# A change to a kernel

A Trainium2 kernel in raw Bass. Each change is traced through the code before it is run; then its result is given, and at the end why.

## The inputs

From the reference program:

~~~python
D_MODEL = 1024
BATCH = 1
SEQ = 512
DEPTH = 2
CHUNK = 64
N_MIXERS = 2
N_A_LAYERS = (DEPTH + 1) // 2
N_B_LAYERS = DEPTH // 2
SGU_CHUNK = 2 * CHUNK
SGU_HALF = D_MODEL
SGU_GROUPS = 16
SGU_GROUP_DIM = SGU_HALF // SGU_GROUPS
RWKV_HEAD_DIM = 64
RWKV_HEADS = D_MODEL // RWKV_HEAD_DIM
DECAY_LORA = 64
AAA_LORA = 64
GATE_LORA = 160
GN_EPS = 64e-5
N_SHIFT_MIX = 6
FFN_DIM = 2816
CONV_WIDTH = 3
RMS_EPS = 1e-6
DEPTH_2 = 1
GRID_W = 64
WIN_H_MAX = 8
WIN_W = 16
ATTN_HEADS = 8
ATTN_HEAD_DIM = 64
ATTN_WIDTH = ATTN_HEADS * ATTN_HEAD_DIM
DN_HEADS = 4
DN_HEAD_DIM = 128
DN_WIDTH = DN_HEADS * DN_HEAD_DIM
DN_CONV = 5
DN_CHUNK = 64
D_MIX = ATTN_WIDTH + DN_WIDTH
IN_COLS = 3 * ATTN_WIDTH + 4 * DN_WIDTH + 4 * DN_HEADS
N_GROUPS = 8
EXPERTS_PER_GROUP = 8
N_EXPERTS = N_GROUPS * EXPERTS_PER_GROUP
TOP_K_IN_GROUP = 2
D_EXPERT = D_MODEL // 4
MOE_BLOCK = 256
EPS = 1e-6
_drawn_inputs = setup_inputs
def setup_inputs(seed=0):
    out = dict(first_inputs(seed))
    for name, value in second_inputs(seed + 1).items():
        if name != "x":
            out[name + "_2"] = value
    return out
def setup_inputs(seed=0):
    import zlib
    import numpy as np
    out = dict(_drawn_inputs(seed))
    spreads = {}
    factors = {'sgu_g_v': 3.198,
     'rwkv_w1': 8.0,
     'rwkv_w2': 8.0,
     'rwkv_a1': 8.0,
     'rwkv_a2': 8.0,
     'rwkv_ln_b': 2.775,
     'ln1_g_2': 3.812,
     'attn_q_norm_g_2': 7.062,
     'attn_k_norm_g_2': 7.128,
     'attn_out_norm_g_2': 15.359,
     'dn_out_norm_g_2': 7.665,
     'ln2_g_2': 4.716,
     'router_group_b_2': 22.301,
     'router_expert_b_2': 16.935}
    for name, (base, spread) in spreads.items():
        noise = np.random.default_rng([zlib.crc32(name.encode()), seed]).standard_normal(out[name].shape)
        drawn = base * np.exp(spread * noise) if base else spread * noise
        out[name] = __import__('jax').numpy.asarray(drawn.astype(out[name].dtype))
    for name, factor in factors.items():
        out[name] = (out[name] * factor).astype(out[name].dtype)
    return out
~~~

## The kernel

This version passes the check below. Parts that the changes do not touch are left out, as marked.

~~~python
from contextlib import ExitStack
import numpy as np
import concourse.bass as bass
from concourse import mybir
F32 = mybir.dt.float32
F32R = mybir.dt.float32r
I32 = mybir.dt.int32
BF16 = mybir.dt.bfloat16
ALU = mybir.AluOpType
ACT = mybir.ActivationFunctionType
AX = mybir.AxisListType
MUL, ADD, SUB, MAX, MIN = ALU.mult, ALU.add, ALU.subtract, ALU.max, ALU.min
S = 512
# ... lines 14 to 34 left out
def const_columns():
# ... lines 36 to 38 left out
    for name, n in (("ident", 128), ("ones", 128), ("blk", 128), ("i2", 64), ("up", 128), ("lo", 128), ("eye16", 256),
# ... lines 40 to 45 left out
def constants():
# ... lines 47 to 54 left out
    put("ident", np.eye(128))
# ... lines 56 to 82 left out
        self.board, self.engine, self.sem = board, engine, sem
# ... lines 84 to 140 left out
    def wait_ge(self, sem, value):
        if self.real and self.met.get(sem.num, 0) < value:
            self.met[sem.num] = value
            self.real.wait_ge(sem, value)
# ... lines 145 to 197 left out
class Kit:
# ... lines 199 to 202 left out
        self.ps = ctx.enter_context(nc.psum_tensor("ps", [128, 8, 512], F32))
# ... lines 204 to 224 left out
    def cst(self, name, n, k=0):
        at = self.c[name] + k
        return self.CST[:, at:at + n]
# ... lines 228 to 230 left out
    def mask(self, name, n):
        return self.cst(name, 64).rearrange("p (a j) -> p a j", a=1).to_broadcast([128, n, 64])
    def memory(self):
        self.CST, self.PRM, at = self.lay(FIRST, ("cst", [128, self.c["n"]]), ("prm", [128, self.pc["n"]]))
# ... lines 235 to 370 left out
        self.before = {}
# ... lines 372 to 399 left out
    def signals(self):
# ... lines 401 to 428 left out
        (self.w_low, self.x_low, self.sumsq, self.normed, self.dve_out, self.conv, self.dve_mix, self.dve_scale, self.dve_solve,
         self.dve_diag, self.dve_recur, self.dve_group, self.dve_attn, self.dve_delta, self.dve_route, self.dve_expert) = (
            s(x, "DVE") for x in ("w_low", "x_low", "sumsq", "normed", "dve_out", "conv", "dve_mix", "dve_scale", "dve_solve",
                                  "dve_diag", "dve_recur", "dve_group", "dve_attn", "dve_delta", "dve_route", "dve_expert"))
# ... lines 433 to 459 left out
def gemm_pe(K, e, name, stage, nm, x_high, x_low, mt=2, at=0, ready=None, begin=0, between=None):
    use = K.u[stage if begin == 0 else f"{stage}{begin}"] - begin
# ... lines 462 to 485 left out
    for ch in chunks:
# ... lines 487 to 519 left out
def norm_pe(K, e, stage):
# ... lines 521 to 524 left out
    e.matmul(K.ps[:, u % 8], K.cst("ones", 128), K.T[0], start=True, stop=True).then_inc(*K.norm_sum.mark(stage))
# ... lines 526 to 533 left out
def x_high_act(K, e, stage, k, x, token, high, free=()):
# ... lines 535 to 566 left out
def norm_in_place_dve(K, e, stage, gain, gk, free=()):
# ... lines 568 to 625 left out
def last_norms_pe(K, e):
    for stage, room in (("n_ln1", K.T[0]), ("n_fin", K.T[4])):
# ... lines 628 to 631 left out
        e.matmul(K.ps[:, u % 8], K.cst("ones", 128), room, start=True, stop=True).then_inc(*K.norm_sum.mark(stage))
# ... lines 633 to 655 left out
def sgu_sp(K, e):
# ... lines 657 to 663 left out
    e.dma_start(K.CST[:, :], A["consts"]).then_inc(*K.const_in.landing("consts"))
# ... lines 665 to 687 left out
def first_norms_pe(K, e):
# ... lines 689 to 691 left out
    for n in range(4):
        last = e.matmul(K.ps[:, u % 8, n:n + 1], K.T[0][:, 128 * n:128 * n + 128], K.cst("ones", 1), start=True, stop=True)
    last.then_inc(*K.norm_sum.mark("n_col"))
    u = K.u["n_mix0"]
    e.matmul(K.ps[:, u % 8], K.cst("ones", 128), K.T[0], start=True, stop=True).then_inc(*K.norm_sum.mark("n_mix0"))
# ... lines 697 to 735 left out
    e.activation(K.T[5], rows, ACT.Ln, bias=K.prm("eps"), scale=1.0 / D).then_inc(*K.rstd.mark("n_mix0", "ln"))
# ... lines 737 to 739 left out
    e.activation(K.T[5], K.T[5], ACT.Exp, scale=-0.5).then_inc(*K.rstd.mark("n_mix0", "r"))
    for ch in range(4):
# ... lines 742 to 782 left out
    for ch in range(4):
# ... lines 784 to 837 left out
    gemm_pe(K, e, up, up, 2, K.XHA, K.XLA, ready=f"open{l}", between=lambda K, e: norm_pe(K, e, f"n_ffn{l}"))
# ... lines 839 to 981 left out
def project_pe(K, e):
# ... lines 983 to 987 left out
    for j in range(KT):
# ... lines 989 to 992 left out
        e.matmul(K.ps[:, u % 8], K.cst("blk", 128), K.AR[:, 0, j], start=True, stop=True).then_inc(*K.gemm_sum.mark("kk", j))
# ... lines 994 to 1006 left out
    for m in range(0, KT, 2):
        gemm_pe(K, e, "rwkv_v", "turn5", 2, *pair_of(K, 5), begin=m)
        for j in (m, m + 1):
# ... lines 1010 to 1013 left out
            e.matmul(K.ps[:, u % 8], K.cst("blk", 128), bonus_room(K, j), start=True, stop=True).then_inc(*K.scale_sum.mark(j))
# ... lines 1015 to 1177 left out
def values_pe(K, e):
    e.wait_ge(*K.act_out("turn5", KT - 1))
    for i in range(8):
# ... lines 1181 to 1183 left out
        for q in range(4):
            last = e.transpose(K.ps[:, i % 4, 128 * q:128 * q + 128], K.VF[:, 4 * half + q, 128 * n:128 * n + 128], K.cst("ident", 128))
# ... lines 1186 to 1237 left out
def diagonal_pool(K, e, name, T, TT, n0, free):
# ... lines 1239 to 1243 left out
    e.tensor_copy(X[:, 0].rearrange("p i j -> p (i j)"), K.cst("eye16", 256)).then_inc(*K.pool_solve.mark(name, "eye"))
# ... lines 1245 to 1267 left out
    e.tensor_copy(X[:, 1], X[:, 0].rearrange("p i j -> p j i")).then_inc(*K.dve_diag.mark(name, "both"))
# ... lines 1269 to 1307 left out
def solve_pool(K, e, q):
# ... lines 1309 to 1318 left out
    e.tensor_copy(X[:, 0].rearrange("p i j -> p (i j)"), K.cst("eye16", 256)).then_inc(*K.pool_solve.mark(name, "eye"))
# ... lines 1320 to 1327 left out
    for i in range(2):
        for l in (4, 5):
            M = K.T[2 * i + l - 4].rearrange("p (a j) -> p a j", j=64)
            e.tensor_tensor(M, MT[:, 8 * i:8 * i + 8], K.cst("up", 64, 64 * (l - 4)).rearrange("p (a j) -> p a j", a=1).to_broadcast(
                [128, 8, 64]), MUL).then_inc(*K.pool_solve.mark(q, "masked", i, l))
def front_pe(K, e, q):
# ... lines 1334 to 1354 left out
    for c in range(2):
        for jl in range(2):
            b = take()
            for n in range(4):
                f = 128 * n + 64 * c
                for left, p in ((K.KB, 64 * c), (K.B, 64 - 64 * c)):
                    last = e.matmul(K.ps[p:p + 64, b, 128 * n:128 * n + 128], left[:, 2 * q + jl, f:f + 64], K.cst("ident", 128),
# ... lines 1362 to 1379 left out
def front_act(K, e, q):
# ... lines 1381 to 1404 left out
    if q == 3:
        e.wait_ge(*K.dve_recur(0, "rh", 7))
# ... lines 1407 to 1441 left out
        e.tensor_tensor(pr, FB[:, i:i + 1, js].to_broadcast([128, n, n]), X[:, 0, js, js].rearrange("p j c -> p c j"), MUL).then_inc(
            *K.dve_diag.mark(name, n, "product"))
        e.wait_ge(*K.dve_diag(name, n, "product"))
        e.tensor_reduce(X[:, 0, i, js], pr, AX.X, ADD).then_inc(*K.dve_diag.mark(name, n, "sum"))
        if n % 2 == 0:
            yield
    e.wait_ge(*K.dve_diag(name, 15, "sum"))
    e.tensor_copy(X[:, 1], X[:, 0].rearrange("p i j -> p j i")).then_inc(*K.dve_diag.mark(name, "both"))
    yield from nothing(5)
def back_pe(K, e, q):
    TT = set_of(K, q)["TT"]
    v = 0
    def take():
        nonlocal v
        for t in solve_emptied(K, f"b{q}", v):
            e.wait_ge(*t)
        v += 1
        return solve_bank(f"b{q}", v - 1)
    e.wait_ge(*K.inv_in[f"rw{q}"](f"rw{q}", 7, 1))
    for l in (4, 5):
        for i in range(2):
            b = take()
            o = K.ps[:, b].rearrange("p (a j) -> p a j", j=64)
            M = K.T[2 * i + l - 4].rearrange("p (a j) -> p a j", j=64)
            e.wait_ge(*K.pool_solve(q, "masked", i, l))
            if l == 5:
                e.wait_ge(*K.dve_solve(q, 4, i, "TT"))
            for a in range(8):
                for h in (0, 64):
                    last = e.matmul(o[h:h + 64, a], M[h:h + 64, a], K.TN[h:h + 64, 8 * i + a], start=True, stop=True)
            last.then_inc(*K.solve_sum.mark(q, l, i, "Z"))
            yield
        for i in range(2):
            e.wait_ge(*K.act_solve(q, l, i, "Z"))
            for name, left, right in (("T", TT, K.ZZ), ("TT", K.ZZ, TT)):
                if l == 5 and name == "T":
                    continue
                b = take()
                o = K.ps[:, b].rearrange("p (a j) -> p a j", j=64)
                for a in range(8):
                    for h in (0, 64):
                        last = e.matmul(o[h:h + 64, a], left[h:h + 64, 8 * i + a], right[h:h + 64, 8 * i + a], start=True, stop=True)
                last.then_inc(*K.solve_sum.mark(q, l, i, name))
                yield
    yield from nothing(2)
def back_act(K, e, q):
    for l in (4, 5):
        for i in range(2):
            v = (0 if l == 4 else 6) + i
            e.wait_ge(*K.solve_sum(q, l, i, "Z"))
            e.activation(K.ZZ[:, 8 * i:8 * i + 8], K.ps[:, solve_bank(f"b{q}", v)].rearrange("p (a j) -> p a j", j=64), ACT.Copy).then_inc(
                *K.act_solve.mark(q, l, i, "Z"))
            K.board.empty(("solve", SOLVE_AT[f"b{q}"] + v), K.act_solve(q, l, i, "Z"))
            yield
        yield from nothing(4)
def back_dve(K, e, q):
    TT = set_of(K, q)["TT"]
    for l in (4, 5):
        yield from nothing(2)
        for i in range(2):
            names = ("T", "TT") if l == 4 else ("TT",)
            yield from nothing(len(names) - 1)
            for k, name in enumerate(names):
                v = 2 + 2 * i + k if l == 4 else 8 + i
                e.wait_ge(*K.solve_sum(q, l, i, names[-1]))
                X = (K.TN if name == "T" else TT)[:, 8 * i:8 * i + 8]
                if l == 5:
                    e.wait_ge(*K.dve_solve(q, 4, i, "TT"))
                e.tensor_tensor(X, K.ps[:, solve_bank(f"b{q}", v)].rearrange("p (a j) -> p a j", j=64), X, ADD).then_inc(
                    *K.dve_solve.mark(q, l, i, name))
                K.board.empty(("solve", SOLVE_AT[f"b{q}"] + v), K.dve_solve(q, l, i, name))
            yield
    yield from nothing(2)
def abreast(*stretches):
    left = list(stretches)
    while left:
        for g in list(left):
            try:
                next(g)
            except StopIteration:
# ... lines 1522 to 1527 stand in the diff
    for t in K.board.all_at("recur", q):
        e.wait_ge(*t)
    e.wait_ge(*K.dve_solve(q, 5, 1, "TT"))
    e.wait_ge(*K.act_solve(q, "akv", 1))
    for ch in range(8):
        n, c = ch // 2, ch % 2
        P_ = slice(64 - 64 * c, 128 - 64 * c)
        f = 64 * ch
        e.wait_ge(*(K.dve_recur(q, "st", ch - 1) if ch else K.dve_recur(q, "zero")))
        for par in range(2):
            r = slice(64 * par, 64 * par + 64)
            for jl in range(2):
                j = 2 * q + jl
# ... lines 1541 to 1546 stand in the diff
            for jl in range(2):
                hl = 2 * jl + par
# ... lines 1549 to 1554 stand in the diff
        if ch:
            e.wait_ge(*K.dve_recur(q, "y", ch - 1))
        for par in range(2):
            r = slice(64 * par, 64 * par + 64)
            for jl in range(2):
                e.matmul(K.ps[r, 3, 64 * jl:64 * jl + 64], turned_keys(K, q, c)[:, n, 128 * jl + 64 * par:128 * jl + 64 * par + 64],
                         K.VU[:, c, par, jl], start=True, stop=True)
        for par in range(2):
            r = slice(64 * par, 64 * par + 64)
            for jl in range(2):
# ... lines 1565 to 1570 stand in the diff
    def values(ch):
        p = slice(64 * (ch % 2), 64 * (ch % 2) + 64)
        if ch > 1:
            e.wait_ge(*K.recur_sum(q, ch - 2, "s"))
        elif q:
            e.wait_ge(*K.recur_sum(q - 1, 7, "s"))
        e.activation(K.VU[p, ch % 2], K.VT[p, ch // 2, 256 * q:256 * q + 256].rearrange("p (j a v) -> p a j v", j=2, a=2),
                     ACT.Copy).then_inc(*K.act_recur.mark(q, "v", ch))
    for t in K.board.all_at("recur", q):
        e.wait_ge(*t)
    values(0)
    for ch in range(8):
        c = ch % 2
        P_ = slice(64 - 64 * c, 128 - 64 * c)
        if ch < 7:
            values(ch + 1)
        yield
        e.wait_ge(*K.recur_sum(q, ch, "u"))
        e.activation(K.VU[P_, c], K.ps[P_, 2, 0:256].rearrange("p (a j v) -> p a j v", a=2, j=2), ACT.Copy).then_inc(
            *K.act_recur.mark(q, "u", ch))
        yield
        yield
def recur_dve(K, e, q):
    z = set_of(K, q)
    K.board.point("DVE", "recur", q)
    for t in K.board.all_at("recur", q):
        e.wait_ge(*t)
    e.memset(K.ST[:, :, :], 0.0).then_inc(*K.dve_recur.mark(q, "zero"))
    for ch in range(8):
        n, c = ch // 2, ch % 2
        P_ = slice(64 - 64 * c, 128 - 64 * c)
        e.wait_ge(*K.recur_sum(q, ch, "a"))
        e.tensor_tensor(K.RH[P_], K.ps[P_, 0:2, 0:128].rearrange("p a (j v) -> p a j v", j=2),
                        z["AKV"][P_, n].rearrange("p (a j v) -> p a j v", a=2, j=2), ADD).then_inc(*K.dve_recur.mark(q, "rh", ch))
        if ch:
            e.wait_ge(*K.dve_recur(q, "y", ch - 1))
        for par in range(2):
            e.tensor_copy(K.Y1[64 * par:64 * par + 64], K.ps[64 * par:64 * par + 64, par, 256:384].rearrange("p (j v) -> p j v", j=2)).then_inc(
                *K.dve_recur.mark(q, "y1", ch, par))
        yield
        yield
        e.wait_ge(*K.recur_sum(q, ch, "s"))
        e.tensor_tensor(K.ST[:, :, :], K.ST[:, :, :], K.ps[:, 3, 0:128].rearrange("p (j v) -> p j v", j=2), ADD).then_inc(
            *K.dve_recur.mark(q, "sum", ch))
        e.wait_ge(*K.dve_recur(q, "sum", ch))
        e.tensor_tensor(K.ST[:, :, :], K.ST[:, :, :], K.PC[:, 2 * q:2 * q + 2, ch:ch + 1].to_broadcast([128, 2, 64]), MUL).then_inc(
            *K.dve_recur.mark(q, "st", ch))
        e.tensor_tensor(K.AR[:, 1, 2 * q:2 * q + 2, 64 * ch:64 * ch + 64], K.ps[:, 3, 128:256].rearrange("p (j v) -> p j v", j=2),
                        K.Y1[:, :, :], ADD).then_inc(*K.dve_recur.mark(q, "y", ch))
        yield
def group_bank(K, js, i):
    if 6 in js:
        return (K.u["late_groups"] + i) % 8
    return 4 + (i + (6 if 3 in js else 0)) % 4
def group_room(K, js, i):
    return K.T[i + (3 if 3 in js else 0)]
def group_emptied(K, js, i):
    g = i + (6 if 3 in js else 0)
    if 6 in js:
        return []
    if g < 4:
        return K.board.emptied(("solve", SOLVE_AT["end"] - 4 + g))
    first, i = EARLY_GROUPS[(g - 4) // 6], (g - 4) % 6
    return [K.dve_group(first[i], "centred") if i < 3 else K.act_group(first[i - 3], "ln")]
def group_pe(K, e, js):
    w = len(js)
    K.board.point("PE", "group", js[0])
    for i, j in enumerate(js):
        for t in group_emptied(K, js, i):
            e.wait_ge(*t)
        e.wait_ge(*K.dve_recur(j // 2, "y", 7))
        e.matmul(K.ps[:, group_bank(K, js, i)], K.cst("blk", 128), K.AR[:, 1, j], start=True, stop=True).then_inc(*K.group_sum.mark(j, "mean"))
    yield
    yield
    for i, j in enumerate(js):
        for t in group_emptied(K, js, w + i):
            e.wait_ge(*t)
        e.wait_ge(*K.act_group(j, "square"))
        e.matmul(K.ps[:, group_bank(K, js, w + i)], K.cst("blk", 128), group_room(K, js, i), start=True, stop=True).then_inc(
            *K.group_sum.mark(j, "var"))
# ... lines 1651 to 1872 left out
def squares_pe(K, e, name, of):
    for m in range(8):
# ... lines 1875 to 1878 left out
        e.matmul(K.ps[:, u % 8], K.cst(of, 128), square_room(K, name, m), start=True, stop=True).then_inc(*K.norm_sum.mark(name, m))
def layer2_pe(K, e):
# ... lines 1881 to 1891 left out
    for n in range(4):
        last = e.transpose(K.ps[:, u % 8, 16 * n:16 * n + 16], ab_room(K)[:, 128 * n:128 * n + 128], K.cst("ident", 128)[0:16, 0:16])
# ... lines 1894 to 1903 left out
    e.matmul(K.ps[:, b, 0:16], K.cst("cumf", 128), GG[:, 0:16], start=True, stop=True)
    e.matmul(K.ps[:, b, 16:32], K.cst("cumb", 128), GG[:, 16:32], start=True, stop=True)
    e.matmul(K.ps[:, b, 32:64], K.cst("blk", 128), GG, start=True, stop=True)
    e.matmul(K.ps[:, b, 64:96], K.cst("half", 128), GG, start=True, stop=True)
    e.matmul(K.ps[:, b, 96:128], K.cst("half", 128, 128), GG, start=True, stop=True).then_inc(*K.delta_sum.mark("decay"))
# ... lines 1909 to 2107 left out
def inside_pe(K, e):
    for n in range(4):
        for d in range(2):
# ... lines 2111 to 2124 left out
            for h in range(4):
                last = e.matmul(K.ps[:, 4, 64 * h:64 * h + 64], K.GT[:, x % 2, h], K.cst("i2", 64), start=True, stop=True)
# ... lines 2127 to 2138 left out
def inside_dve(K, e):
    for n in range(4):
        o = K.ps[:, 5].rearrange("p (h a j) -> p h a j", h=4, a=2)
        for d in range(2):
# ... lines 2143 to 2149 left out
            e.tensor_tensor(K.GT[:, x % 2], K.cst("blk", 128).rearrange("p (a j) -> p a j", a=1).to_broadcast([128, 4, 128]),
# ... lines 2151 to 2177 left out
def attention_pe(K, e):
# ... lines 2179 to 2188 left out
    def turn(i):
# ... lines 2190 to 2192 left out
        for k in range(4):
            last = e.transpose(K.ps[:, 6, 128 * k:128 * k + 128], K.PM[i % 2][:, 128 * k:128 * k + 128], K.cst("ident", 128))
# ... lines 2195 to 2207 left out
    def rows(b):
# ... lines 2209 to 2211 left out
        for k in range(4):
            last = e.transpose(K.ps[:, 6, 128 * k:128 * k + 128], K.AO[:, 128 * k:128 * k + 128], K.cst("ident", 128))
# ... lines 2214 to 2327 left out
def delta_pe(K, e):
# ... lines 2329 to 2335 left out
    ident = K.cst("ident", 128)
    for n in range(4):
        b = take("dn_vk", 2 * n)
        for h in range(4):
            last = e.transpose(K.ps[:, b, 128 * h:128 * h + 128], K.DV[:, h, 128 * n:128 * n + 128], ident)
        last.then_inc(*K.delta_sum.mark("v", n))
        b = take("dn_vk", 2 * n + 1)
        for h in range(4):
            last = e.transpose(K.ps[:, b, 128 * h:128 * h + 128], K.KQ[:, 0, h, 128 * n:128 * n + 128], ident)
        last.then_inc(*K.delta_sum.mark("k", n))
    for d in range(2):
        for h in range(4):
            b = take("dn_q", 4 * d + h)
            for n in range(4):
                last = e.matmul(K.ps[:, b, 128 * n:128 * n + 128], K.sc["EG"][:, d, n, h:h + 1].to_broadcast([128, 128]), ident,
# ... lines 2351 to 2411 left out
        for d, (ch, n, hf, p) in enumerate(geo):
# ... lines 2413 to 2433 left out
        ch = s if d == 0 else 7 - s
# ... lines 2435 to 2470 left out
        for d, (ch, n, hf, p) in enumerate(chunks_of(s)):
# ... lines 2472 to 2519 left out
        for d, (ch, n, hf, p) in enumerate(geo):
# ... lines 2521 to 2526 left out
        for d, (ch, n, hf, p) in enumerate(geo):
# ... lines 2528 to 2537 left out
def delta_pool(K, e):
    for t in K.board.all_at("attended"):
        e.wait_ge(*t)
    for d in range(2):
        for l in (4, 5):
            for i in (2 * d, 2 * d + 1):
                e.tensor_tensor(masked_room(K, i, l), K.MM[:, 8 * i:8 * i + 8],
                                K.cst("up" if d else "lo", 64, 64 * (l - 4)).rearrange("p (a j) -> p a j", a=1).to_broadcast([128, 8, 64]),
# ... lines 2546 to 2560 left out
        for d, (ch, n, hf, p) in enumerate(chunks_of(s)):
# ... lines 2562 to 2571 left out
def out2_pe(K, e):
    for t in K.board.all_at("delta"):
        e.wait_ge(*t)
    for h in range(4):
        u = K.u["sq_oo"] + h
        e.wait_ge(*K.square("sq_oo", h))
        e.matmul(K.ps[:, u % 8], K.cst("ones", 128), K.T[h], start=True, stop=True).then_inc(*K.norm_sum.mark("sq_oo", h))
# ... lines 2579 to 2595 left out
        e.activation(K.T[h], K.T[h], ACT.Exp, scale=-0.5).then_inc(*K.rstd.mark("sq_oo", h, "r"))
# ... lines 2597 to 2623 left out
def along(K, name, n):
    return K.cst(name, n).rearrange("p (a j) -> p a j", a=1).to_broadcast([128, 4, n])
TOKS = [(n, half, x) for n in range(4) for half in range(2) for x in ("H", "XN")]
def route_pe(K, e):
# ... lines 2628 to 2637 left out
    for i, (n, half, x) in enumerate(TOKS):
# ... lines 2639 to 2641 left out
        for q in range(4):
            last = e.transpose(K.ps[:, u % 8, 128 * q:128 * q + 128], (K.H if x == "H" else K.XN)[:, 4 * half + q, 128 * n:128 * n + 128],
                               K.cst("ident", 128))
# ... lines 2645 to 2651 left out
    for n in range(4):
        for m in range(n):
            e.matmul(K.ps[:, b, 64 * n:64 * n + 64], K.cst("ones", 128), mm[:, m], start=m == 0, stop=False)
        e.matmul(K.ps[:, b, 64 * n:64 * n + 64], K.cst("tri", 128), mm[:, n], start=n == 0, stop=True)
    for m in range(4):
        last = e.matmul(K.ps[:, b, 256:320], K.cst("ones", 128), mm[:, m], start=m == 0, stop=m == 3)
# ... lines 2658 to 2685 left out
def route_dve(K, e):
# ... lines 2687 to 2743 left out
    e.tensor_tensor_scan(cum[:, :], K.cst("ones", 64), ob[:, :], 0.0, MUL, ADD).then_inc(*mark("cum"))
# ... lines 2745 to 2747 left out
    for s in range(2):
# ... lines 2749 to 2782 left out
        e.tensor_tensor(o[:, :, :], o[:, :, :], over(K.cst("pair", 4, 4 * s), 2 * NP), MUL).then_inc(*mark("slots", s))
# ... lines 2784 to 2798 left out
    e.tensor_tensor(ovf[:, :, :], cum[:, :].rearrange("p (a j) -> p a j", a=1).to_broadcast([128, NOV, 64]),
                    K.cst("iota16", NOV).rearrange("p (j a) -> p j a", a=1).to_broadcast([128, NOV, 64]), ALU.is_le).then_inc(*mark("over", 0))
# ... lines 2801 to 2825 left out
def load_gate_up(K, e, i, index=None):
# ... lines 2827 to 2836 left out
def load_down(K, e, i, index=None, counted=True):
# ... lines 2838 to 2867 left out
def turn_pe(K, e, q):
    v = K.XG[q % 3][:, :].rearrange("p (f k) -> p k f", k=KT)
    e.wait_ge(*gathered(K, q))
    for half in range(2):
# ... lines 2872 to 2875 left out
        for k in range(4):
            last = e.transpose(K.ps[:, 2 + half, 128 * k:128 * k + 128], v[:, 4 * half + k], K.cst("ident", 128))
# ... lines 2878 to 2917 left out
def turn_hidden_pe(K, e, q):
# ... lines 2919 to 2924 left out
    for j in range(2):
        last = e.transpose(K.ps[:, 2, 128 * j:128 * j + 128], v[:, j], K.cst("ident", 128))
# ... lines 2927 to 2961 left out
    before = {s: s.n for s in K.board.signals}
# ... lines 2963 to 2965 left out
def over_the_counts(K, e, engine, body, last=None):
# ... lines 2967 to 3002 left out
        K.regs[engine] = e.real.value_load(K.OVI[0:1, NOV:NOV + 1], min_val=0, max_val=NOV)
# ... lines 3004 to 3193 left out
        K = Kit(nc, ctx, A, out)
        K.skipped, K.regs, K.index = {}, {}, {}
# ... lines 3196 to 3327 left out
~~~

## The check

Each version is built for the chip and then run in the instruction-level simulator with its race detector on. The run must end, and the outputs must be finite and agree with the reference within bounds. A version can fail by a data race, a semaphore race, a deadlock, NaN or inf, wrong values, a read of memory that it has not written, or a refusal by the build. The simulator fills memory that was never written with NaN and refuses most reads of bytes that still belong to an earlier tile. The race detector takes semaphore waits and drains, with what follows from them, as order. Queue order serves between TensorE's matmuls and transposes, except in the row-tile case below; on another engine it does not order a compute instruction's write after an earlier compute instruction's read, whatever the distance. It also counts as data races, when nothing orders them, two engines on one PSUM bank and 32-partition quadrant, reads included; two matmuls from different row tiles of one tiling mode into one bank and quadrant; and two Pool instructions in which different Q7 cores both read or both write the same 16 partitions, the cores being counted from each operand's start partition. A wait on an engine's compute instruction covers its earlier compute instructions. Most reads of SBUF or PSUM bytes last written under another tensor's name are refused, padding included.

## Change 1, to the kernel above

~~~diff
--- before.py
+++ after.py
@@ -1522,6 +1522,8 @@
                 left.remove(g)
         if left:
             yield
+def between_pe(K, e, b, n):
+    e.matmul(K.ps[:, b, 0:n], K.cst("ident", 128), K.CST[:, 0:n], start=True, stop=True)
 def recur_pe(K, e, q):
     z = set_of(K, q)
     K.board.point("PE", "recur", q)
@@ -1541,6 +1543,7 @@
                 e.matmul(K.ps[P_, par, 64 * jl:64 * jl + 64], K.AR[r, 0, j, f:f + 64], K.ST[r, jl], start=True, stop=True)
                 last = e.matmul(K.ps[r, par, 256 + 64 * jl:256 + 64 * jl + 64], K.ST[r, jl], K.AR[r, 1, j, f:f + 64], start=True, stop=True)
         last.then_inc(*K.recur_sum.mark(q, ch, "a"))
+        between_pe(K, e, 2, 128)
         yield
         e.wait_ge(*K.dve_recur(q, "rh", ch))
         for par in range(2):
@@ -1549,6 +1552,9 @@
                 last = e.matmul(K.ps[P_, 2, 128 * par + 64 * jl:128 * par + 64 * jl + 64], z["TT"][P_, 4 * hl + n], K.RH[P_, par, jl],
                                 start=True, stop=True)
         last.then_inc(*K.recur_sum.mark(q, ch, "u"))
+        if ch:
+            e.wait_ge(*K.dve_recur(q, "y", ch - 1))
+        between_pe(K, e, 3, 128)
         yield
         e.wait_ge(*K.act_recur(q, "u", ch))
         e.wait_ge(*K.act_recur(q, "v", ch))
@@ -1565,6 +1571,7 @@
                 it = 4 * (2 * jl + par) + n
                 last = e.matmul(K.ps[r, 3, 128 + 64 * jl:192 + 64 * jl], K.VU[:, c, par, jl], z["RKB"][:, it, c], start=True, stop=True)
         last.then_inc(*K.recur_sum.mark(q, ch, "s"))
+        between_pe(K, e, 2, 256)
         yield
 def recur_act(K, e, q):
     K.board.point("ACT", "recur", q)
~~~

### Trace

1. The diff, hunk by hunk.
- Hunk 1: new `between_pe(K, e, b, n)`, one matmul into `K.ps[:, b, 0:n]` from `ident` and `K.CST[:, 0:n]`, all 128 partitions, no wait, no increment.
- Hunk 2: `between_pe(K, e, 2, 128)` after the "a" group: bank 2, columns 0:128.
- Hunk 3: after the "u" group, a wait on `dve_recur(q, "y", ch - 1)` when `ch`, then bank 3, columns 0:128.
- Hunk 4: `between_pe(K, e, 2, 256)` after the "s" group: bank 2, columns 0:256.

2. Operands. `ident` is [128, 128] of `CST`, the moving operand is [128, n] of `CST` with n at most 256, and the output fits one bank of 512 fp32. `ident`, `ones` and `blk` alone give 384 columns, all loaded by `e.dma_start(K.CST[:, :], A["consts"])`; `norm_pe` reads `CST` on TensorE long before. Legal and written.

3. Who reads bank 2? ScalarE, after `recur_sum(q, ch, "u")`, copies `K.ps[P_, 2, 0:256]` and marks `act_recur(q, "u", ch)`. With ch = 0, `P_` is 64:128; with ch = 1, 0:64. The fillers write all four quadrants, so each must be ordered against that copy.

4. Hunk 4, bank 2. In trip ch TensorE passes `e.wait_ge(*K.act_recur(q, "u", ch))` before the "s" group, so the copy of trip ch is complete before the filler. The next copy waits on "u" of ch + 1, a later TensorE instruction, which covers the filler. For ch = 0 to 6 both sides are closed.

5. Hunk 2, bank 2. Trip ch: the copy of ch - 1 was awaited in trip ch - 1; the copy of ch waits on "u" of ch, issued after the filler. Does the filler spoil values? The "u" matmuls have `start=True` and cover columns `128*par + 64*jl`: 0, 64, 128, 192, each 64 wide, on `P_`. Everything ScalarE copies is overwritten. For ch = 0 the `all_at("recur", q)` waits precede, and the "u" group writes bank 2 after them with only a DVE wait added behind the filler.

6. Hunk 3, bank 3. VectorE reads `K.ps[:, 3, 0:128]` ("sum") and `K.ps[:, 3, 128:256]` ("y") after `recur_sum(q, ch, "s")`. The filler of trip ch follows the wait on "y" of ch - 1, the later of the two reads, covering "sum". The reads of trip ch wait on "s" of ch, which comes after the filler. The "s" matmuls rewrite columns 0:64 and 64:128 for r = 0:64 and 64:128 with `start=True`, so no filler data reaches `K.ST`.

7. Can the new wait hang? "y" of ch - 1 needs `recur_sum(q, ch - 1, "s")`, already issued. TensorE has also just waited on "rh" of ch, which VectorE issues after "y" of ch - 1. It is met at once. For ch = 0, `recur_dve` marks "zero" and "rh" after any "y" 7 of q - 1 on its queue, and TensorE waits on both.

8. Row tiles. The Trainium skill, page "PSUM — Partial Sum Buffer", states that two TensorE writes from different row tiles of one tiling mode into one bank and quadrant collide. In bank 2, "u" of trip ch uses rows `P_` into partitions `P_`, alternating quadrants per trip. The filler uses the full 128-row array, another tiling mode than these 64 by 64 matmuls. In bank 3 the "s" matmuls take `K.VU[:, c, par, jl]` on 128 rows, starting at row 0 like the filler. No pair of different row tiles in one mode arises, and the page "TensorE: Matmul & The Clock Gate" states that matmuls start and end in program order.

9. Last trip, ch = 7, hunk 4. The filler into bank 2 follows the marked "s" matmul and carries no increment. Other engines waiting on `recur_sum(q, 7, "s")` are not ordered after it. Who touches bank 2 next? Any ScalarE or VectorE read of a fresh result waits on a later TensorE mark, which covers the filler. A direct write to bank 2 by those engines without such a wait is not among the printed lines; `solve_bank` and the schedule are left out.

10. Do stretches interleaved with `recur_pe` hold bank 2 or 3? `recur_pe` already owns banks 0 to 3 across its yields, `group_bank` gives 4 to 7 for early groups, and the late groups are issued behind TensorE's "y" 7 wait. The filler widens bank 2 from `P_` to all partitions, yet `P_` alternates over both halves, so columns 0:256 are already in recurrent use.

11. Weighing. No printed line leaves a filler unordered against a reader, and all filler data is overwritten before being read. The riskiest access is the bank 3 filler, closed by the wait on `dve_recur(q, "y", ch - 1)` and by the "s" mark after it. The residual risk is the trailing bank 2 write at ch = 7. The version should pass.

Verdict before the run: it passes the check (chance of passing: 82 in 100).

### Result

The version passed the check. It also gave the right result on a Trainium2 chip.

## Why change 1 passed

A near version failed with a data race:

~~~text
PsumBankConflict: PSUM bank conflict (core 0): DVE READ(ps) and the earlier PE WRITE(ps) both use PSUM bank 3, partitions 0-31, and nothing orders them: the earlier instruction is PE instruction #3638 and engine DVE is only synchronized with PE instructions through #3637.
Prior Instruction I-4289 :  PE Matmult out=[dt.float32@ps_set+1792:[[4096, 128], [1, 256]]] in=[dt.float32@cst_49_set:[[2032, 128], [1, 256]], dt.float32@cst_49_set:[[2032, 128], [1, 128]]] start_tensor_calc=True stop_tensor_calc=True tile_size=(128, 128) tile_position=(0, 0) 
[cut]
~~~

From that version to this one:

~~~diff
--- before.py
+++ after.py
@@ -1523,6 +1523,6 @@
         if left:
             yield
-def between_pe(K, e, n):
-    e.matmul(K.ps[:, 3, 256:256 + n], K.cst("ident", 128), K.CST[:, 0:n], start=True, stop=True)
+def between_pe(K, e, b, n):
+    e.matmul(K.ps[:, b, 0:n], K.cst("ident", 128), K.CST[:, 0:n], start=True, stop=True)
 def recur_pe(K, e, q):
     z = set_of(K, q)
@@ -1544,5 +1544,5 @@
                 last = e.matmul(K.ps[r, par, 256 + 64 * jl:256 + 64 * jl + 64], K.ST[r, jl], K.AR[r, 1, j, f:f + 64], start=True, stop=True)
         last.then_inc(*K.recur_sum.mark(q, ch, "a"))
-        between_pe(K, e, 128)
+        between_pe(K, e, 2, 128)
         yield
         e.wait_ge(*K.dve_recur(q, "rh", ch))
@@ -1553,5 +1553,7 @@
                                 start=True, stop=True)
         last.then_inc(*K.recur_sum.mark(q, ch, "u"))
-        between_pe(K, e, 128)
+        if ch:
+            e.wait_ge(*K.dve_recur(q, "y", ch - 1))
+        between_pe(K, e, 3, 128)
         yield
         e.wait_ge(*K.act_recur(q, "u", ch))
@@ -1570,5 +1572,5 @@
                 last = e.matmul(K.ps[r, 3, 128 + 64 * jl:192 + 64 * jl], K.VU[:, c, par, jl], z["RKB"][:, it, c], start=True, stop=True)
         last.then_inc(*K.recur_sum.mark(q, ch, "s"))
-        between_pe(K, e, 256)
+        between_pe(K, e, 2, 256)
         yield
 def recur_act(K, e, q):
~~~

Each filler writes a bank that no other engine reads until a later marked TensorE instruction. The rule is the Trainium skill's, page "PSUM — Partial Sum Buffer": two engines on one bank and 32-partition quadrant collide, even at disjoint columns.

The near version put every filler in `K.ps[:, 3, 256:256 + n]`. The message agrees: offset 1792 is 3 × 512 + 256, and `[1, 256]` is the filler after the "s" group. VectorE waits on `recur_sum(q, ch, "s")` and reads bank 3. It is synchronized through #3637, likely that marked matmul, and the filler is #3638. The message does not name the read; it is likely `K.ps[:, 3, 0:128]` ("sum"), columns the filler never writes.

Here that filler is `between_pe(K, e, 2, 256)`. ScalarE's copy of bank 2 is complete, because TensorE passed `e.wait_ge(*K.act_recur(q, "u", ch))`, and the next copy waits on the later "u" mark. The filler after "a" also goes to bank 2, since VectorE may still be reading bank 3 for ch - 1. The filler after "u" takes bank 3, since ScalarE is then copying bank 2; it follows the waits on "rh" of ch and "y" of ch - 1. Later `start=True` matmuls overwrite filler data before any read.

The trace in hindsight. Steps 3 to 6 decided it: each filler was set between the last read of its bank and the next marked matmul. Step 7 correctly found the added wait already covered by the wait on "rh"; the version without it is not run. Steps 9 and 10 rested on left-out lines: `solve_bank`, the schedule and `K.u["late_groups"]`. The pass settles, for the simulator, that the trailing bank 2 write at ch = 7 and the interleaved stretches do not conflict. The trace named the bank 3 filler as riskiest; the near version failed at the filler after "s", which step 4 closed with the right wait.

To carry over. When an unmarked matmul is added behind a marked one, list every engine that this mark or an earlier one releases and check that none reads or writes the same PSUM bank and quadrant with nothing to order it against the matmul; unused columns of that bank give no protection.
